# A change to a kernel

A Trainium2 kernel in raw Bass. Each change is traced through the code before it is run; then its result is given, and at the end why.

## The inputs

From the reference program:

~~~python
D_MODEL = 1024
BATCH = 1
SEQ = 256
DEPTH = 2
CTX_LEN = 256
GRID_W = 64
EPS = 1e-6
MLA_HEADS = 4
MLA_Q_RANK = 256
MLA_KV_RANK = 128
MLA_NOPE = 64
MLA_ROPE = 32
MLA_V = 64
ROPE_BASE = 10000.0
Q_BLOCK = 128
NA_HEADS = 4
NA_DIM = 64
NA_KR = 8
NA_KC = 16
ML_HEADS = 4
ML_QK = 64
ML_V = 128
ML_CHUNK = 128
N_EXPERTS = 16
D_EXPERT = 1024
EC_FACTOR = 2
MLA_W = MLA_HEADS * MLA_V
NA_W = NA_HEADS * NA_DIM
ML_W = ML_HEADS * ML_V
IN_SIZES = (MLA_Q_RANK, MLA_KV_RANK, MLA_ROPE,
            NA_W, NA_W, NA_W,
            ML_HEADS * ML_QK, ML_HEADS * ML_QK, ML_W, ML_W, 4 * ML_HEADS,
            3 * D_MODEL)
D_IN = sum(IN_SIZES)
kernel_name = 'hybrid_mla_natten_mlstm_ecmoe_diffusion'
_drawn_inputs = setup_inputs
def setup_inputs(seed: int = 0) -> dict:
    key = jax.random.key(seed)
    ks = iter(jax.random.split(key, 32))
    nrm = lambda shape, scale: jax.random.normal(next(ks), shape, jnp.float32) * scale
    L, D = DEPTH, D_MODEL
    f_bias = jnp.linspace(3.0, 6.0, ML_HEADS)
    gate_base = jnp.concatenate([jnp.zeros(ML_HEADS), f_bias, jnp.zeros(ML_HEADS), f_bias])
    return {
        'x': nrm((BATCH, SEQ, D), 1.0),
        'c': nrm((BATCH, D), 1.0),
        'ctx': nrm((BATCH, CTX_LEN, D), 1.0),
        'c_ctx': nrm((D,), 1.0),
        'w_mod': nrm((L, D, 6 * D), 0.5 * D ** -0.5),
        'b_mod': nrm((L, 6 * D), 0.02),
        'g_pre1': 1.0 + nrm((L, D), 0.02),
        'g_post1': 1.0 + nrm((L, D), 0.02),
        'g_pre2': 1.0 + nrm((L, D), 0.02),
        'g_post2': 1.0 + nrm((L, D), 0.02),
        'w_in': nrm((L, D, D_IN), D ** -0.5),
        'g_q': 1.0 + nrm((L, MLA_Q_RANK), 0.02),
        'g_kv': 1.0 + nrm((L, MLA_KV_RANK), 0.02),
        'w_uq': nrm((L, MLA_Q_RANK, MLA_HEADS, MLA_NOPE + MLA_ROPE), MLA_Q_RANK ** -0.5),
        'w_ukv': nrm((L, MLA_KV_RANK, MLA_HEADS, MLA_NOPE + MLA_V), MLA_KV_RANK ** -0.5),
        'rpb': nrm((L, NA_HEADS, 2 * NA_KR - 1, 2 * NA_KC - 1), 0.1),
        'b_ml_gates': gate_base + nrm((L, 4 * ML_HEADS), 0.1),
        'g_ml': 1.0 + nrm((L, ML_W), 0.02),
        'w_br_mla': nrm((L, MLA_W, D), MLA_W ** -0.5),
        'w_br_na': nrm((L, NA_W, D), NA_W ** -0.5),
        'w_br_ml': nrm((L, ML_W, D), ML_W ** -0.5),
        'w_out': nrm((L, D, D), D ** -0.5),
        'w_router': nrm((L, D, N_EXPERTS), D ** -0.5),
        'w_e1': nrm((L, N_EXPERTS, D, D_EXPERT), D ** -0.5),
        'w_e3': nrm((L, N_EXPERTS, D, D_EXPERT), D ** -0.5),
        'w_e2': nrm((L, N_EXPERTS, D_EXPERT, D), D_EXPERT ** -0.5),
    }
def setup_inputs(seed=0):
    import zlib
    import numpy as np
    out = dict(_drawn_inputs(seed))
    spreads = {}
    factors = {'g_post2': 3.091, 'g_q': 7.716, 'g_kv': 2.715, 'rpb': 5.281}
    for name, (base, spread) in spreads.items():
        noise = np.random.default_rng([zlib.crc32(name.encode()), seed]).standard_normal(out[name].shape)
        drawn = base * np.exp(spread * noise) if base else spread * noise
        out[name] = jnp.asarray(drawn.astype(out[name].dtype))
    for name, factor in factors.items():
        out[name] = (out[name] * factor).astype(out[name].dtype)
    return out
~~~

## The kernel

This version passes the check below. Parts that the changes do not touch are left out, as marked.

~~~python
from contextlib import ExitStack
import numpy as np
import concourse.bass as bass
from concourse import mybir
F32 = mybir.dt.float32
ALU = mybir.AluOpType
ACT = mybir.ActivationFunctionType
AX = mybir.AxisListType
P = 128
D = 1024
KD = D // P
CTX = 256
SEQ = 256
T = CTX + SEQ
# ... lines 15 to 17 left out
HEADS = 4
# ... lines 19 to 25 left out
N_EXP = 16
# ... lines 27 to 29 left out
SLOT = 2048
BLK = SLOT // KD
C_CQ, C_CKV, C_NQ, C_NK, C_NV = 0, 256, 416, 672, 928
C_MQ, C_MK, C_MV, C_MO, C_MG, C_BG = 1184, 1440, 1696, 2208, 2720, 2736
# ... lines 34 to 49 left out
        self.tq = slice(self.t0, T)
        self.nt = len(self.chunks)
        self.ns = len(self.streams)
# ... lines 53 to 58 left out
UNITS0, PAIRS0 = 32, 8
LAYER0 = dict(
    params_mg=16, params=64, wgp_ready=1, wuqr_ready=1, v_ones=1, rel_loaded=16 * 2 * HEADS, rel_ready=1,
    n1_rstd=4, n1_xn=4, n1_tr=KD, n1_lat=KD, n1_ctx=KD, n2_rstd=4, router_scaled=1, shift_ready=1, xt_lo=4, xt_hi=4, xt_act=5, xt_dve=3,
    abs_f=1, log1p=1, rows_ready=1, rows_tr=1, cols_ready=1, sc_ready=HEADS, e1_ready=4 * PAIRS0,
# ... lines 64 to 70 stand in the diff
    hid_ready=N_EXP, hid_tr=N_EXP, hidT_ready=N_EXP, y_taken=N_EXP + 1, y_parts=1,
    scattered=32, ya_added=25, post2_squared=5,
)
def before(name, l):
    return LAYER0[name] * l
# ... lines 76 to 82 left out
def weight_loads(layer):
# ... lines 84 to 103 left out
    loads += [("out", layer, nb) for nb in range(D // BLK)]
    return loads
def ring_loads(layer):
# ... lines 107 to 113 stand in the diff
def _assign_banks():
    turn = 0
# ... lines 116 to 131 left out
def pj_index(l, name):
    if l == 0 and name in FIRST_PROJECTIONS:
        return FIRST_PROJECTIONS.index(name)
    return l * len(PROJECTIONS) + ORDERS[l].index(name)
# ... lines 136 to 142 left out
BASE = []
_n = 0
# ... lines 145 to 155 stand in the diff
    for l in range(2):
        spare = [None] * len(ring_loads(l)) + [SPARE[l].get(j) for j in range(len(EXPERT_LOADS))]
# ... lines 158 to 164 left out
            SLOT_OF.append(slot)
            USE.append(count[slot])
# ... lines 167 to 182 stand in the diff
    return n % 2, 2, 5
def early_products(l, i):
    nu = len(Layer(l).units)
    if l:
        return 4 * max(2, 7 * EARLY * i // nu)
# ... lines 188 to 209 left out
def backbone(nc, x, c, ctx, c_ctx, w_mod, b_mod, g_pre1, g_post1, g_pre2, g_post2, w_in, g_q, g_kv, w_uq, w_ukv,
             rpb, b_ml_gates, g_ml, w_br_mla, w_br_na, w_br_ml, w_out, w_router, w_e1, w_e3, w_e2, rope, out):
    with ExitStack() as stack:
# ... lines 213 to 215 left out
        def sem(name):
            if name not in sems:
                sems[name] = stack.enter_context(nc.semaphore(name))
            return sems[name]
# ... lines 220 to 222 left out
        held = sb("held", SLOT)
        shared = sb("shared", 5120)
        row = [shared[:, 512 * i:512 * i + 512] for i in range(7)]
        mod_tmp, b_row, g_row = row[3:6]
# ... lines 227 to 230 left out
        mixer_consts = sb("mixer_consts", 2176)
# ... lines 232 to 242 left out
        vrow = sb("vrow", P)
        vcol = sb("vcol", 32)
        cT = sb("cT", KD, 32)
# ... lines 246 to 248 left out
        pick = sb("pick", 2, 32)
# ... lines 250 to 256 stand in the diff
            assert at + n <= ARENA, (at, dims)
            v = arena[:, at:at + n]
            if len(dims) == 1:
                return v
            names = "abcde"[:len(dims)]
            return v.rearrange(f"p ({' '.join(names)}) -> p {' '.join(names)}",
                               **{k: d for k, d in zip(names, dims)})
        hT = view(0, KD, T)
        mT = view(4096, HEADS, T)
# ... lines 266 to 274 left out
        sgo = view(14352, HEADS, T)
# ... lines 276 to 284 left out
        junk1 = view(19968, D)
# ... lines 286 to 292 left out
        krt = view(9728, 2, SEQ)
        kr_a, kr_b = (krt[64:96, b, :] for b in range(2))
        qrt = view(21520, HEADS, SEQ)
# ... lines 296 to 302 stand in the diff
        branches = [view(12304 + 4096 * b, SLOT).rearrange("p (k n) -> p k n", k=KD) for b in range(2)]
        merged = view(8192, KD, T)
        mod_acc = [view(20992, SLOT), view(18448, SLOT)]
        Ym = view(14336, 4, D)
        G1 = view(18432, 2, D)
# ... lines 308 to 313 left out
        Yg = view(12288, 2, D)
        Ya = view(14336, 4, D)
        sghs, hids, hidTs = ([view(18432 + 512 * b, 512), view(18432 + 256 * b, 256)] for b in range(3))
# ... lines 317 to 331 stand in the diff
        def token_quarters(l):
            n = L_TOKENS[l] // 2
            return [hT[:, 4 * kh:4 * kh + 4, T - L_TOKENS[l] + n * th:T - L_TOKENS[l] + n * th + n] for th in range(2) for kh in range(2)]
        def token_sums_of(l):
# ... lines 336 to 338 left out
            return [v.rearrange("p (k t) -> p k t", k=4) for v in (held[:, 0:1024], held[:, 1024:2048], wuq_flat)] + [A21]
# ... lines 340 to 346 stand in the diff
            v = w.rearrange("p (k n) -> p k n", k=KD)
            return [v[:, 4 * kh:4 * kh + 4, P * fh:P * fh + P] for kh in range(2) for fh in range(2)]
        ps = stack.enter_context(nc.psum_tensor("ps", [P, 8, 512], F32))
# ... lines 350 to 353 left out
        spare_slots = {"held": held[:, :], **{f"mix{i}": view(SLOT * i, SLOT) for i in range(4)},
                       "ctx_rows": X[:, 0:2, :].rearrange("p a d -> p (a d)"), "mixer_consts": mixer_consts[:, 0:SLOT],
                       "old_rows": shared[:, 1024:3072], "params": shared[:, 3072:5120],
                       "ya0": view(14336, SLOT), "ya1": view(16384, SLOT), "yg": view(12288, SLOT),
# ... lines 358 to 364 stand in the diff
            return sem(f"weights_landed_{SLOT_OF[n]}")
        maxima = nc.dram_tensor("maxima", [2, 2 * HEADS, T], F32)
        gates1 = nc.dram_tensor("gates1", [2, 2, D], F32)
# ... lines 368 to 371 left out
        def _(sp):
            for s, src in ((1, x), (0, ctx)):
                sp.dma_start(X[:, 2 * s:2 * s + 2, :], src.rearrange("a (c p) d -> p (a c) d", p=P)).then_inc(sem("x_loaded"), 16)
            def first_weights(half):
# ... lines 376 to 382 stand in the diff
                elif name == "held":
                    if l:
                        sp.wait_ge(used, expert_load(0, *EXPERT_LOADS[120]) + 1)
                    else:
                        sp.wait_ge(sem("mg_branch"), 24)
# ... lines 388 to 390 left out
                elif name == "mixer_consts" and l == 0:
                    sp.wait_ge(sem("mg_branch"), 24)
                elif name == "mixer_consts":
                    sp.wait_ge(sem("roped"), before("roped", l) + 1)
                    sp.wait_ge(sem("proj_ready"), pj_index(l, "v3") + 1)
# ... lines 396 to 401 left out
                elif name == "ya0":
                    if l:
                        sp.wait_ge(sem("merged"), before("merged", l) + KD)
# ... lines 405 to 421 left out
            for l in range(2):
                n_ring, n_expert = BASE[l], BASE[l] + len(ring_loads(l))
                for (kind, lw, *a), j in issue_order(l):
                    if kind == "mod4":
                        sp.wait_ge(sem("mg_branch"), 24)
# ... lines 427 to 432 left out
                    if kind == "gate1":
                        sp.wait_ge(sem("gates1_stored"), 48 if l else 32)
                        sp.wait_ge(sem("mg_branch"), before("mg_branch", l) + (16 if l else 24))
                        sp.wait_ge(sem("mod_summed"), 5 if l else 3)
                        for s in layers[l].streams:
                            sp.dma_start(G1[:, s, :], gates1[l, s:s + 1, :].to_broadcast([P, D])).then_inc(sem(f"gate1_landed_{s}"), 16)
                        continue
                    n = n_ring if j is None else n_expert + j
                    if kind == "branch":
# ... lines 442 to 449 left out
                        else:
                            sp.wait_ge(sem("mg_branch"), before("mg_branch", l) + 6 * (jp - 1))
                        cols = slice(jp * BLK, (jp + 1) * BLK)
                        for k0, w in ((0, w_br_mla), (2, w_br_na), (4, w_br_ml)):
                            k1 = k0 + w.shape[1] // P
# ... lines 455 to 490 left out
                sp.wait_ge(sem("x_post2"), before("x_post2", 1) + n_out + 1)
# ... lines 492 to 494 left out
        def _(pool):
# ... lines 496 to 500 left out
            def params(l):
# ... lines 502 to 507 left out
                    pool.dma_start(wuq[:, k, :, 0:QK], w_uq[l, k * P:(k + 1) * P, :, :]).then_inc(sem("params"), 16)
# ... lines 509 to 511 left out
                                   w_ukv[l, :, :, 64 * part:64 * part + 64]).then_inc(sem("params"), 16)
# ... lines 513 to 536 left out
            def mod_rows_load(o):
# ... lines 538 to 540 left out
                gains = {0: (None, g_pre1), 1: (g_post1, None), 2: (g_pre2, g_post2)}[g]
# ... lines 542 to 606 left out
                    pool.wait_ge(sem("x_post2"), 4)
# ... lines 608 to 614 left out
            def rope_weights(l):
                pool.wait_ge(sem("params"), before("params", l) + 64)
# ... lines 617 to 623 left out
                    pool.wait_ge(sem("x_post2"), 4)
# ... lines 625 to 665 left out
            def token_sums(l):
# ... lines 667 to 671 left out
                if l:
                    pool.wait_ge(sem("proj_ready"), pj_index(l, "kr_parts") + 1)
                pool.tensor_tensor(S1, A21, A22, ALU.add).then_inc(sem("token_sums"), 1)
                pool.wait_ge(sem("token_sums"), done_ + 1)
                subtract(S2, S1, A11).then_inc(sem("token_sums"), 1)
                if l == 0:
                    pool.wait_ge(sem("proj_ready"), pj_index(l, "q3") + 1)
                subtract(S3, A11, A21).then_inc(sem("token_sums"), 1)
                pool.wait_ge(sem("token_sums"), done_ + 3)
                if l == 0:
                    pool.wait_ge(sem("proj_ready"), pj_index(l, "v3") + 1)
# ... lines 683 to 689 stand in the diff
                load = gate_block(l, n)
                B11, B12, B21, B22 = quarters(w_slot(load))
                T1, T2, T4 = weight_sums_of(l, n)
                made = before("weight_sums", l) + 4 * n
                t1, t2, t3, t4 = (T1, B12, B11, "P5"), (T2, B22, T1, "P6"), (B12, B22, B12, None), (T4, B21, T2, "P4")
                pool.wait_ge(landed(load), 16 * USE[load])
                for i in which:
                    o, a, b, last_read = ((t1, t2, t3, t4) if n < EARLY else (t1, t2, t4, t3))[i]
                    if n and last_read:
                        pool.wait_ge(sem("products"), product_done(l, n - 1, last_read))
                    if i:
                        pool.wait_ge(sem("weight_sums"), made + i)
                    subtract(o, a, b).then_inc(sem("weight_sums"), 1)
            def gate_sums_made(l):
                token_sums(l)
                for n in range(1, BLOCKS):
                    if n == EARLY:
                        pool.wait_ge(sem("attn_v"), before("attn_v", l) + len(layers[l].units) // 2)
# ... lines 708 to 712 left out
            def router_weights(l):
                pool.wait_ge(sem("mg_branch"), before("mg_branch", l) + 24)
                pool.wait_ge(sem("router_loaded"), 64 * (l + 1))
                pool.wait_ge(sem("mod_col"), 6 if l else 3)
                pool.wait_ge(sem("proj_ready"), pj_index(l, "q3") + 1)
# ... lines 718 to 751 left out
        def _(pe):
            taken = [0]
            def next_slot():
                n = taken[0]
                taken[0] += 1
                pe.wait_ge(landed(n), 16 * USE[n])
                return w_slot(n)
# ... lines 759 to 845 left out
                mm.then_inc(sem("proj_ready"), 1)
                slot_done[0] += release
            def blk(w, n=BLK):
                return w[:, 0:KD * n].rearrange("p (k n) -> p k n", k=KD)
            def feature_major(l, name, w, j, tok, release):
                project(l, name, lambda b: b[:, tok],
                        [(w[:, k, j * P:(j + 1) * P], hT[:, k, tok]) for k in range(KD)], release)
# ... lines 853 to 855 left out
            for l, L in enumerate(layers):
                tq = L.tq
# ... lines 858 to 912 left out
                            mm.then_inc(sem("proj_ready"), 1)
# ... lines 914 to 943 left out
                    mm.then_inc(sem("proj_ready"), 1)
# ... lines 945 to 1053 left out
                pe.wait_ge(sem("proj_taken"), pj_index(l, "kr_parts") + 1)
# ... lines 1055 to 1057 left out
                pe.matmul(ps[96:128, PROJECTION_BANK[i], 0:SEQ], sum4_turned[:, :], kr_parts[:, CTX:T], start=True, stop=True)\
                    .then_inc(sem("proj_ready"), 1)
                pe.wait_ge(sem("proj_taken"), pj_index(l, "ckv") + 1)
                project(l, "ckv_sum", lambda b: b[:, :], [(ones[:, :], sq[:, 2, :])])
                pe.wait_ge(sem("proj_taken"), pj_index(l, "cq1") + 1)
                project(l, "cq_sum", lambda b: b[:, tq], [(ones[:, :], sq[:, k, tq]) for k in range(2)])
                def turn_heads(hs):
                    for h in hs:
                        if h >= 2:
                            pe.wait_ge(sem("hm_taken"), before("hm_taken", l) + h - 1)
                        for t in L.chunks:
                            mm = transpose(ps[:, 4 + h % 2, t * P:(t + 1) * P], hml[:, t, h, :], P)
                            if slot_done[0]:
# ... lines 1071 to 1094 stand in the diff
                    nkey = T if t >= 2 else CTX
                    if i >= 2:
# ... lines 1097 to 1112 left out
                def values(i):
# ... lines 1114 to 1117 left out
                    if i >= 4:
                        pe.wait_ge(sem("attn_o"), before("attn_o", l) + i // 2 - 1)
# ... lines 1120 to 1123 left out
                    mm.then_inc(sem("attn_v"), 1)
                def gate_matmul(n, p, k, w):
# ... lines 1126 to 1130 left out
                    early_ = n < EARLY
                    name = order_of(n)[p]
                    o, wt, at = dict(P1=(A, B11, A11), P2=(B, B21, A12), P6=(A, T2, S2), P5=(C, T1, S1), P7=(A, T3, S3),
# ... lines 1134 to 1140 stand in the diff
                            elif n >= EARLY + 2:
                                pe.wait_ge(sem("gate_added"), added_before(l, n - 1))
                        elif name == "P2":
                            if n and n != EARLY:
                                pe.wait_ge(sem("part_copied"), copied)
                        elif name == "P6":
                            pe.wait_ge(sem("token_sums"), tokens + 2)
                            pe.wait_ge(sem("weight_sums"), sums + 2)
                            pe.wait_ge(sem("part_copied"), copied + 1)
                        elif name == "P5":
                            pe.wait_ge(sem("weight_sums"), sums + 1)
                            if early_:
                                pe.wait_ge(sem("gate_added"), added + 1)
                            elif n > EARLY:
                                pe.wait_ge(sem("gate_added"), added - 2)
                        elif name == "P7":
                            pe.wait_ge(sem("token_sums"), tokens + 3)
                            pe.wait_ge(sem("weight_sums"), sums + (3 if early_ else 4))
                            pe.wait_ge(sem("part_copied"), copied + (2 if early_ else 3))
                        elif name == "P3":
                            pe.wait_ge(sem("token_sums"), tokens + 4)
                            pe.wait_ge(sem("part_copied"), copied + (3 if early_ else 2))
                        else:
                            pe.wait_ge(sem("weight_sums"), sums + (4 if early_ else 3))
                            pe.wait_ge(sem("gate_added"), added + (2 if early_ else 1))
# ... lines 1166 to 1168 left out
                    if k == 3:
                        mm.then_inc(sem("products"), 1)
# ... lines 1171 to 1199 left out
                pe.wait_ge(sem("attn_o"), before("attn_o", l) + nu // 2)
                pe.wait_ge(sem("proj_taken"), pj[0])
                pe.nop().then_inc(used, 1)
                def branch_product(u, wb):
                    jp, m, half = u // 6, u // 2 % 3, u % 2
                    cols = slice(half * P, (half + 1) * P)
                    k0, src = ((0, aT["mla"]), (2, aT["na"]), (4, mT))[m]
                    nk_ = 4 if m == 2 else 2
# ... lines 1208 to 1213 stand in the diff
                        mm = pe.matmul(ps[:, branch_bank(u), tq], wb[:, k0 + k, cols], src[:, k, tq],
                                       start=k == 0, stop=k == nk_ - 1)
                        if freed and k == nk_ - 2:
                            mm.then_inc(used, freed)
                    mm.then_inc(sem("mg_branch"), 1)
                    merge_mods(l, u)
                def seven_products(n, u, w, wb):
                    assert taken[0] - 1 == gate_block(l, n)
                    for p in range(7):
                        for k in range(4):
                            gate_matmul(n, p, k, w)
                        if LATE_ORDER[p] == "P3":
                            branch_product(u, wb)
                    branch_product(u + 1, wb)
                for jp in range(KD // 2):
                    wb = branches[jp % 2]
                    pe.wait_ge(sem(f"branch_landed_{jp % 2}"), 48 * (2 * l + jp // 2 + 1))
# ... lines 1231 to 1237 stand in the diff
                def spread_gate2():
# ... lines 1239 to 1245 left out
                pe.wait_ge(sem("merged"), before("merged", l) + KD)
# ... lines 1247 to 1332 left out
                mm.then_inc(sem("choice_tr"), 1)
# ... lines 1334 to 1337 left out
                mm.then_inc(sem("choice_tr"), 1)
# ... lines 1339 to 1368 left out
                def scatter(g):
                    pe.wait_ge(sem("y_taken"), before("y_taken", l) + (g + 1) * GROUP)
                    pe.wait_ge(sem("gt_ready"), before("gt_ready", l) + g + 1)
                    pe.wait_ge(sem("ya_added"), before("ya_added", l) + 1 + NB_ * g)
                    for o in range(NB_):
# ... lines 1374 to 1380 stand in the diff
                        si, c2, half = o // 4, (o // 2) % 2, o % 2
                        mm = pe.matmul(ps[:, final_bank(L, o), :], ident[:, :],
                                       Ya[:, 2 * L.streams[si] + c2, half * 512:(half + 1) * 512],
                                       start=True, stop=False, skip_group_check=True)
                def last_scatter():
                    for o in range(NB_):
                        si, c2, half = o // 4, (o // 2) % 2, o % 2
                        if o < 2:
                            pe.wait_ge(sem("y_taken"), before("y_taken", l) + N_EXP + half)
# ... lines 1390 to 1396 stand in the diff
                        if e % GROUP == 0 and m == 0:
# ... lines 1398 to 1466 left out
                        pe.wait_ge(sem("gt_ready"), before("gt_ready", l) + GROUPS)
# ... lines 1468 to 1483 left out
        def _(act):
# ... lines 1485 to 1487 left out
                ins.then_inc(sem("act_own"), 1)
                act.wait_ge(sem("act_own"), done[0])
            def copy(o, i):
                return act.activation(o, i, ACT.Copy)
# ... lines 1492 to 1501 left out
            def norm_stat(which, t, junk):
                own(act.activation(junk, X[:, t, :], ACT.Square, accum_out=stat[:, t:t + 1]))
                rstd(stat[:, t:t + 1], stat[:, t:t + 1], D).then_inc(sem(f"n{which}_rstd"), 1)
# ... lines 1505 to 1513 left out
            def bank(l, name):
                i = pj_index(l, name)
                assert i == pj[0]
                pj[0] += 1
                act.wait_ge(sem("proj_ready"), i + 1)
                return ps[:, PROJECTION_BANK[i], :]
            def took(ins):
                ins.then_inc(sem("proj_taken"), 1)
            def took_plain(o, i, func=ACT.Copy, scale=1.0):
                took(act.activation(o, i, func, scale=scale))
# ... lines 1524 to 1534 left out
            for l, L in enumerate(layers):
                tq, nt = L.tq, L.nt
# ... lines 1537 to 1616 left out
                act.wait_ge(sem("act_own"), done[0])
# ... lines 1618 to 1634 left out
                copy(kr_a, b[64:96, CTX:T])
                took(copy(kr_b, b[96:128, 0:SEQ]))
                for j, (name, n_) in ((1, ("ckv_sum", P)), (0, ("cq_sum", Q_RANK))):
                    b = bank(l, name)
# ... lines 1639 to 1646 stand in the diff
                    b = bank(l, f"q{h}")
                    act.activation(qT[0:QK, h, tq], b[0:QK, tq], ACT.Copy, scale=scale)
                    took_plain(qrt[64:96, h, :], b[QK:P, CTX:T], scale=scale)
                for hp in range(HEADS // 2):
                    b = bank(l, f"k{hp}")
                    copy(kT[0:64, 2 * hp, :], b[0:64, :])
# ... lines 1653 to 1662 stand in the diff
                    if i >= 2:
                        act.wait_ge(sem("attn_v"), before("attn_v", l) + i // 2)
                    copy(PT[i % 2][:, 0:n_], ps[:, 2 + i % 2, 0:n_]).then_inc(sem("attn_pt"), 1)
                half1, half2 = (slice(L.t0 + L_TOKENS[l] // 2 * i, L.t0 + L_TOKENS[l] // 2 * (i + 1)) for i in range(2))
                def part_copy(n, name, g0, g1):
# ... lines 1668 to 1672 left out
                    act.wait_ge(sem("products"), product_done(l, n, name))
                    copy(dst, src).then_inc(sem("part_copied"), 1)
                nu = len(L.units)
                for i in range(nu + 1):
# ... lines 1677 to 1683 left out
                    if i < nu:
                        for n, p in ended(l, i):
                            part_copy(n, EARLY_ORDER[p], early[2 * n], early[2 * n + 1])
                    if i >= 1:
                        pt_copy(i - 1)
                act.wait_ge(sem("attn_o"), before("attn_o", l) + nu // 2)
# ... lines 1690 to 1700 stand in the diff
                        act.wait_ge(sem("mg_used"), before("mg_used", l) + u - 1)
                        part_copy(n, "P5", s0, s1)
                        part_copy(n, "P6", s0, s1)
                        part_copy(n, "P4", s0, s1)
                        act.wait_ge(sem("gate_added"), added_before(l, n + 1))
                        act.activation(s0[:, tq], s0[:, tq], ACT.Sigmoid).then_inc(sem("mg_sig"), 1)
                    else:
                        act.activation(s0[:, tq], s0[:, tq], ACT.Sigmoid).then_inc(sem("mg_sig"), 1)
# ... lines 1709 to 1713 left out
                def gate2_taken(G):
                    for si, s in enumerate(L.streams):
                        for half in range(2):
                            act.wait_ge(sem("g2_ready"), before("g2_ready", l) + 2 * si + half + 1)
                            copy(G[:, s, 512 * half:512 * half + 512], ps[:, 4 + 2 * si + half, :]).then_inc(sem("g2_taken"), 1)
                def post_stat(which, t, y, junk):
                    own(act.activation(junk, y, ACT.Square, accum_out=stat[:, 40 + t:41 + t]))
                    rstd(stat[:, 40 + t:41 + t], stat[:, 40 + t:41 + t], D).then_inc(sem(f"post{which}_rstd"), 1)
                o = 0
                for j, t in enumerate(L.chunks):
# ... lines 1724 to 1735 left out
                    rstd(stat[:, 40 + t:41 + t], stat[:, 40 + t:41 + t], D).then_inc(sem("post1_rstd"), 1)
# ... lines 1737 to 1749 left out
                rstd(stat[:, tl:tl + 1], stat[:, tl:tl + 1], D).then_inc(sem("n2_rstd"), 1)
# ... lines 1751 to 1764 left out
                def gathered_ctx(g):
                    for k in range(KD):
# ... lines 1767 to 1772 left out
                        if i == 3:
# ... lines 1774 to 1780 stand in the diff
                for e in range(N_EXP + 1):
# ... lines 1782 to 1786 left out
                    if e:
                        act.wait_ge(sem("hid_tr"), before("hid_tr", l) + e)
                        copy(hidTs[l][:, 0:NW], ps[:, 2, 0:NW]).then_inc(sem("hidT_ready"), 1)
# ... lines 1790 to 1811 left out
                def post_last(j):
                    act.wait_ge(sem("scattered"), before("scattered", l) + 4 * L.ns * (GROUPS - 1) + 2 * (j + 1))
# ... lines 1814 to 1818 left out
                    rstd(at, at, D).then_inc(sem("post2_rstd"), 1)
                def post_halves(j):
                    t = L.chunks[j]
                    at, part = stat[:, 40 + t:41 + t], stat[:, 48 + j:49 + j]
                    for half in range(2):
                        act.wait_ge(sem("scattered"), before("scattered", l) + 4 * L.ns * (GROUPS - 1) + 2 * j + half + 1)
# ... lines 1825 to 1827 left out
                        if half == 0:
                            own(act.activation(part, part, ACT.Identity, bias=eps_t[:, 0:1], scale=1.0 / D))
                    own(act.activation(at, at, ACT.Ln, bias=part, scale=1.0 / D))
                    act.activation(at, at, ACT.Exp, scale=-0.5).then_inc(sem("post2_rstd"), 1)
                def stat_next(t):
                    act.wait_ge(sem("x_post2"), t + 1)
                    norm_stat(1, t, junk1)
                if l == 0:
                    post_halves(0)
                    post_last(1)
                    stat_next(0)
# ... lines 1839 to 1848 left out
        def _(dve):
# ... lines 1850 to 1914 left out
            for l, L in enumerate(layers):
                tq, nt = L.tq, L.nt
# ... lines 1917 to 2039 left out
                dve.tensor_tensor(hv, hv, rb, ALU.mult).then_inc(sem("hn_ready"), 1)
# ... lines 2041 to 2043 left out
                dve.wait_ge(sem("proj_taken"), pj_index(l, "kr") + 1)
# ... lines 2045 to 2049 left out
                dve.wait_ge(sem("proj_taken"), pj_index(l, "cq_sum") + 1)
# ... lines 2051 to 2056 left out
                for h in range(HEADS):
                    dve.wait_ge(sem("hm_tr"), before("hm_tr", l) + h + 1)
                    at = COL_GML + 4 * l + h
                    dve.tensor_scalar(mT[:, h, tq], ps[:, 4 + h % 2, tq], vcol[:, at:at + 1], None, ALU.mult)\
                        .then_inc(sem("hm_taken"), 1)
                dve.wait_ge(sem("hm_taken"), before("hm_taken", l) + HEADS)
                def gate_head(h):
# ... lines 2064 to 2077 stand in the diff
                    dve.wait_ge(sem("attn_score"), before("attn_score", l) + i + 1)
                    if kind == "na" and t >= 2:
# ... lines 2080 to 2091 left out
                def head(i):
                    kind, h, t = L.units[i]
                    dve.wait_ge(sem("attn_v"), before("attn_v", l) + i // 2 + 1)
# ... lines 2095 to 2097 left out
                    dve.tensor_copy(to, o).then_inc(sem("attn_o"), 1)
                half1, half2 = (slice(L.t0 + L_TOKENS[l] // 2 * i, L.t0 + L_TOKENS[l] // 2 * (i + 1)) for i in range(2))
                def gate_add(n, quarter, g0, g1):
                    A, B, C = (ps[:, b, 0:L_TOKENS[l] // 2] for b in product_banks(n))
                    early_ = n < EARLY
# ... lines 2103 to 2109 stand in the diff
                    if 1 <= i <= nu:
# ... lines 2111 to 2123 left out
                def gated(u):
# ... lines 2125 to 2127 left out
                    dve.wait_ge(sem("mg_sig"), before("mg_sig", l) + u + 1)
                    dve.wait_ge(sem("mg_branch"), before("mg_branch", l) + u + 1)
                    branch = ps[:, branch_bank(u), tq]
                    if m == 0:
                        dve.tensor_tensor(dst, sg[:, tq], branch, ALU.mult).then_inc(sem("mg_used"), 1)
                    else:
                        dve.tensor_tensor(sg[:, tq], sg[:, tq], branch, ALU.mult).then_inc(sem("mg_used"), 1)
                        dve.wait_ge(sem("mg_used"), before("mg_used", l) + u + 1)
                        ins = dve.tensor_tensor(dst, dst, sg[:, tq], ALU.add)
                        if m == 2:
                            ins.then_inc(sem("merged"), 1)
                            dve.wait_ge(sem("merged"), before("merged", l) + 2 * jp + half + 1)
# ... lines 2140 to 2146 left out
                for u in range(0, 24, 2):
                    if u < 6:
# ... lines 2149 to 2156 stand in the diff
                        gate_add(n, quarter, *g)
                    gated(u)
# ... lines 2159 to 2167 left out
                def post1(j, t):
# ... lines 2169 to 2171 left out
                    for nb in range(4):
# ... lines 2173 to 2182 left out
                        dve.tensor_tensor(Ym[:, t, cols], ps[:, o % 6, 0:BLK], G1[:, s, cols], ALU.mult).then_inc(sem("wo_taken"), 1)
# ... lines 2184 to 2231 left out
                dve.wait_ge(sem("choice_tr"), before("choice_tr", l) + 1)
# ... lines 2233 to 2240 left out
                dve.wait_ge(sem("choice_tr"), before("choice_tr", l) + 2)
# ... lines 2242 to 2272 left out
                        dve.wait_ge(sem("scattered"), before("scattered", l) + g * NB_ + (o + 1))
# ... lines 2274 to 2325 left out
                                                 op0=ALU.mult, op1=ALU.add).then_inc(sem("x_post2"), 1)
# ... lines 2327 to 2354 left out
def final_bank(L, o):
    si, c2, half = o // 4, (o // 2) % 2, o % 2
    return (post_bank(2 * si + c2) if L.ns == 2 else 4 + 2 * c2) + half
# ... lines 2358 to 2401 left out
~~~

## The check

Each version is built for the chip and then run in the instruction-level simulator with its race detector on. The run must end, and the outputs must be finite and agree with the reference within bounds. A version can fail by a data race, a semaphore race, a deadlock, NaN or inf, wrong values, a read of memory that it has not written, or a refusal by the build. The simulator fills memory that was never written with NaN and refuses most reads of bytes that still belong to an earlier tile.

## Change 1, to the kernel above

~~~diff
--- before.py
+++ after.py
@@ -64,7 +64,7 @@
     exp_done=4 * PAIRS0, p_ready=PAIRS0, num_ready=2 * PAIRS0, num_used=2 * PAIRS0, head_rstd=1, hn_ready=1,
     hm_tr=HEADS, mlstm_out=HEADS, hm_taken=HEADS, lowrank_ready=1, roped=1,
     attn_score=UNITS0, attn_max=UNITS0, attn_exp=UNITS0, attn_p=UNITS0, attn_tr=UNITS0, attn_pt=UNITS0,
-    attn_v=UNITS0 // 2, attn_o=UNITS0 // 2, weight_sums=48, products=84, part_copied=48, gate_added=45, token_sums=4, mg_sig=24, mg_branch=24, mg_used=24, merged=KD,
+    attn_v=UNITS0 // 2, attn_o=UNITS0 // 2, weight_sums=52, products=91, part_copied=54, gate_added=48, token_sums=4, mg_sig=24, mg_branch=24, mg_used=24, merged=KD,
     wo_ready=16, wo_squared=16, wo_taken=16, post1_summed=4, g2_ready=4, g2_taken=4, post1_rstd=4, post2_rstd=4,
     x_post1=4, x_post2=4, logit_parts=2, lgT_ready=2, logits=2, logits_used=4, lg_shift=1, lg_exp=1, choice_ready=2, choice_tr=2,
     hot_ready=16, rows_scaled=16, weighted=4, gathered=16, gt_tr=4, gt_ready=4, xs_lat=8, xs_ctx=8, silu=N_EXP,
@@ -107,7 +107,7 @@
     return [w for w in weight_loads(layer) if w[0] != "branch"]
 PROJECTIONS = ["gate_parts", "mq0", "gate_rows", "mq1", "mk0", "mk1", *(f"mv{h}{t}" for h in range(2) for t in range(4)),
       "nq0", "nq1", "nk0", "nk1", *(f"nv{t}" for t in range(4)), "ckv", "kr_parts", "cq0", "cq1", "kr", "ckv_sum", "cq_sum",
-      "mo0", "mo1", *(f"q{h}" for h in range(HEADS)), "k0", "k1", *(f"v{t}" for t in range(4)), "mo2", "mo3"]
+      "mo0", *(f"q{h}" for h in range(HEADS)), "k0", "k1", *(f"v{t}" for t in range(4)), "mo1"]
 FIRST_PROJECTIONS = ["gate_parts", "gate_rows", "mq0", "mq1", "mk0", "mk1"]
 ORDERS = [PROJECTIONS, ["mv00"] + [name for name in PROJECTIONS if name != "mv00"]]
 PROJECTION_BANK, BANK_USED_BY = [], []
@@ -145,11 +145,11 @@
 for _l in range(2):
     BASE.append(_n)
     _n += len(ring_loads(_l)) + len(EXPERT_LOADS)
-SPARE = [{2: "gains", 14: "yg", 17: "xst1", 20: "ya0", 23: "ya1", 56: "mix0", 72: "mix1", 88: "mix2", 104: "mix3", 120: "held", 136: "mixer_consts",
+SPARE = [{3: "gains", 26: "ctx_rows", 14: "yg", 17: "xst1", 20: "ya0", 23: "ya1", 56: "mix0", 72: "mix1", 88: "mix2", 104: "mix3", 120: "held", 136: "mixer_consts",
           40: "old_rows", 152: "params"},
          {2: "ctx_rows", 5: "mixer_consts", 8: "old_rows", 11: "ya0", 14: "mix0", 17: "yg", 20: "mix1", 23: "mix2",
-          26: "mix3", 29: "merged_end", 32: "ya1", 35: "gains", 38: "held", 41: "params"}]
-SPARE_ORDER = [[120, 56, 72, 88, 104, 20, 136], [23, 2, 14, 17, 152, 40], [2, 5, 38, 8, 11], [14, 20, 23, 26], [29, 32, 17, 35, 41]]
+          26: "mix3", 29: "merged_end", 32: "ya1", 35: "gains", 38: "held", 41: "params", 44: "xst1"}]
+SPARE_ORDER = [[120, 56, 72, 88, 104, 20, 136], [23, 3, 14, 17, 152, 40, 26], [2, 5, 38, 8, 11], [14, 20, 23, 26], [29, 32, 17, 35, 41, 44]]
 SLOT_OF, PREVIOUS, USE = [], [], []
 def _assign_slots():
     turn, last, count = 0, {}, {f"mix{i}": 2 for i in range(4)}
@@ -167,16 +167,19 @@
 _assign_slots()
 EARLY_ORDER = ("P1", "P2", "P6", "P5", "P7", "P3", "P4")
 LATE_ORDER = ("P1", "P2", "P5", "P6", "P3", "P4", "P7")
-EARLY, BLOCKS = 3, 12
+EARLY, BLOCKS = 4, 13
 L_TOKENS = (T, SEQ)
 def gate_block(l, n):
-    return BASE[l] + ring_loads(l).index(("in", l, C_BG + n % 3 * D + n // 3 * BLK, BLK))
+    n -= 1
+    return BASE[l] + ring_loads(l).index(("in", l, C_BG + n % 3 * D + n // 3 * BLK if n >= 0 else C_MO + BLK, BLK))
 def order_of(n):
     return EARLY_ORDER if n < EARLY else LATE_ORDER
 def product_done(l, n, name):
     return before("products", l) + 7 * n + 1 + order_of(n).index(name)
 def added_before(l, n):
     return before("gate_added", l) + (3 * n if n <= EARLY else 3 * EARLY + 4 * (n - EARLY))
+def copied_before(l, n):
+    return before("part_copied", l) + 4 * n + (2 if n >= EARLY else 0)
 def product_banks(n):
     if n < EARLY:
         return ((6, 7, 7), (7, 6, 6))[n % 2]
@@ -250,7 +253,7 @@
         eps_t = sb("eps_t", 1)
         stat = sb("stat", 64)
         top8 = sb("top8", 8)
-        ARENA = 23568
+        ARENA = 24080
         arena = sb("arena", ARENA)
         def view(at, *dims):
             n = int(np.prod(dims))
@@ -296,7 +299,7 @@
         nq = view(18448, 2, T)
         nk = view(19472, 2, T)
         nv = view(20496, 4, HEADS * 64)
-        early = [view(at, T) for at in (10240, 10752, 11264, 11776, 21520, 22032)]
+        early = [view(at, T) for at in (10240, 10752, 11264, 11776, 21520, 22032, 22544, 23568)]
         BT = view(8192, HEADS, 6, GRID_W)
         Pa = [view(14352 + 512 * b, T) for b in range(2)]
         PT = [view(15376 + 512 * b, T) for b in range(2)]
@@ -317,15 +320,16 @@
         G2s = [view(8192, 2, D), view(7168, 2, D)]
         junk2 = view(18432, D)
         diag = view(19456, 4, P)
-        aff = view(22016, 4, N_EXP)
+        router_place = view(22016, SLOT)
+        aff = vrow[:, 0:64].rearrange("p (a e) -> p a e", a=4)
         lg = view(22080, 4, N_EXP)
         affT = view(22144, SEQ)
         lgT = view(22400, T)
         wk = [view(22400 + 256 * b, SEQ) for b in range(2)]
-        GT = view(22400, 2, SEQ)
+        GTs = [view(19968, 2, SEQ), cT.rearrange("p (s k) e -> p s (k e)", s=1)]
         msk = view(22912, SEQ)
         csum = view(23168, SEQ)
-        pmT = view(23424, 2, 32)
+        pmT = vrow[:, 64:128].rearrange("p (c r) -> p c r", c=2)
         shl = view(23488, 2, N_EXP)
         wrs = wuq_flat[:, 0:512].rearrange("p (s k e) -> p s k e", s=2, k=KD)
         wsh = wuq_flat[:, 512:768].rearrange("p (s k e) -> p s k e", s=2, k=KD)
@@ -340,7 +344,7 @@
         def weight_sums_of(l, n):
             if l:
                 return [mT[:, :, 0:P], mT[:, :, P:2 * P], view(6144, 4, T)[:, :, 0:P]]
-            places = mixer_consts[:, 1152:1664], view(9728 if n < EARLY else 23040, 512), mod_tmp
+            places = mixer_consts[:, 1152:1664], view(9728 if n < EARLY else 23056, 512), mod_tmp
             return [v.rearrange("p (k n) -> p k n", k=4) for v in places]
         sg_m = [view(14352 + 512 * b, T) for b in range(4)]
         def quarters(w):
@@ -358,7 +362,9 @@
                        "xst1": view(10240, SLOT), "merged_end": view(10240, SLOT), "gains": view(19968, SLOT)}
         def w_slot(n):
             s = SLOT_OF[n]
-            if s == "gains" and n < BASE[1]:
+            if (n >= BASE[1], s) in ((False, "ctx_rows"), (True, "xst1")):
+                return router_place
+            if (n >= BASE[1], s) == (False, "gains"):
                 return G1.rearrange("p s d -> p (s d)")
             return spare_slots[s] if isinstance(s, str) else ring[:, s, :]
         def landed(n):
@@ -376,7 +382,9 @@
                 sp.dma_start(first_w[half], w_in[0, half * D // 2:(half + 1) * D // 2, C_MQ:C_MV].rearrange("(k p) n -> p k n", p=P))\
                     .then_inc(sem(f"first_landed_{half}"), 16)
             def spare_free(l, name):
-                if name[:3] == "mix" and name[3:].isdigit():
+                if (l, name) in ((0, "ctx_rows"), (1, "xst1")):
+                    sp.wait_ge(sem("choice_tr"), before("choice_tr", l) + 2)
+                elif name[:3] == "mix" and name[3:].isdigit():
                     sp.wait_ge(sem("mg_branch"), before("mg_branch", l) + 24)
                     if l == 0:
                         sp.wait_ge(sem("mod_part"), 3 * KD + 4 + int(name[3:]) + 1)
@@ -683,7 +691,7 @@
                     pool.wait_ge(sem("roped"), 1)
                 weight_sums(l, 0, (0, 1))
                 if l == 0:
-                    pool.wait_ge(sem("proj_ready"), pj_index(l, "mo3") + 1)
+                    pool.wait_ge(sem("proj_ready"), pj_index(l, "mo1") + 1)
                 subtract(S4, A12, S2).then_inc(sem("token_sums"), 1)
                 weight_sums(l, 0, (2, 3))
             def weight_sums(l, n, which=range(4)):
@@ -1071,24 +1079,21 @@
                                 mm.then_inc(used, slot_done[0])
                                 slot_done[0] = 0
                         mm.then_inc(sem("hm_tr"), 1)
-                w = blk(next_slot())
-                for j in range(2):
-                    feature_major(l, f"mo{j}", w, j, tq, j == 1)
-                    if j == 0:
-                        pe.wait_ge(sem("hn_ready"), before("hn_ready", l) + 1)
-                        turn_heads((0, 1))
-                turn_heads((2, 3))
+                w_mo = blk(next_slot())
+                feature_major(l, "mo0", w_mo, 0, tq, False)
+                pe.wait_ge(sem("hn_ready"), before("hn_ready", l) + 1)
+                turn_heads((0, 1))
                 pe.wait_ge(sem("lowrank_ready"), before("lowrank_ready", l) + 1)
                 pe.wait_ge(sem("wuqr_ready"), before("wuqr_ready", l) + 1)
                 for h in range(HEADS):
+                    if h == 2:
+                        turn_heads((2, 3))
                     project(l, f"q{h}", lambda b: b[:, tq], [(wuq[:, k, h, :], cq[:, k, tq]) for k in range(2)])
                 for hp in range(HEADS // 2):
                     project(l, f"k{hp}", lambda b: b[:, :], [(wukv[:, 0, hp * P:(hp + 1) * P], ckv[:, :])])
                 for t in range(4):
                     project(l, f"v{t}", lambda b: b[:, 0:256], [(ckv[:, t * P:(t + 1) * P], wukv[:, 1, :])])
-                w = blk(next_slot())
-                for j in range(2):
-                    feature_major(l, f"mo{2 + j}", w, j, tq, j == 1)
+                feature_major(l, "mo1", w_mo, 1, tq, True)
                 last_projection = pj[0]
                 def score(i):
                     kind, h, t = L.units[i]
@@ -1134,7 +1139,7 @@
                                      P3=(C, B22, S4), P4=(A if early_ else B, T4, A22))[name]
                     if k == 0:
                         sums, tokens = before("weight_sums", l) + 4 * n, before("token_sums", l)
-                        copied, added = before("part_copied", l) + 4 * n, added_before(l, n)
+                        copied, added = copied_before(l, n), added_before(l, n)
                         if name == "P1":
                             if 0 < n < EARLY:
                                 pe.wait_ge(sem("gate_added"), added)
@@ -1208,6 +1213,8 @@
                     freed = 0
                     if u >= 2:
                         pe.wait_ge(sem("mg_used"), before("mg_used", l) + u - 1)
+                    if u == 4:
+                        pe.wait_ge(sem("mlstm_out"), before("mlstm_out", l) + HEADS)
                     for k in range(nk_):
                         if k == nk_ - 2 and half:
                             freed = (1 if jp else 0) + mods_done(l, u)
@@ -1231,7 +1238,7 @@
                     for m in range(3):
                         u = 6 * jp + 2 * m
                         if jp:
-                            seven_products(u // 2, u, next_slot(), wb)
+                            seven_products(u // 2 + 1, u, next_slot(), wb)
                         else:
                             branch_product(u, wb)
                             branch_product(u + 1, wb)
@@ -1374,7 +1381,7 @@
                         si, c2, half = o // 4, (o // 2) % 2, o % 2
                         if o >= 4:
                             pe.wait_ge(sem("ya_added"), before("ya_added", l) + NB_ * g + (o - 4 + 2))
-                        pe.matmul(ps[:, 4 + o % 4, :], GT[:, si, c2 * P:(c2 + 1) * P], Yg[:, si, half * 512:(half + 1) * 512],
+                        pe.matmul(ps[:, 4 + o % 4, :], GTs[l][:, si, c2 * P:(c2 + 1) * P], Yg[:, si, half * 512:(half + 1) * 512],
                                   start=True, stop=True).then_inc(sem("scattered"), 1)
                 def sums_into_banks(os):
                     for o in os:
@@ -1390,7 +1397,7 @@
                             pe.wait_ge(sem("y_half"), 2 * l + half + 1)
                         if o == 7:
                             sums_into_banks((7,))
-                        pe.matmul(ps[:, final_bank(L, o), :], GT[:, si, c2 * P:(c2 + 1) * P], Yg[:, si, half * 512:(half + 1) * 512],
+                        pe.matmul(ps[:, final_bank(L, o), :], GTs[l][:, si, c2 * P:(c2 + 1) * P], Yg[:, si, half * 512:(half + 1) * 512],
                                   start=False, stop=True, skip_group_check=True).then_inc(sem("scattered"), 1)
                 def expert_in(e, m):
                     for q in range(4):
@@ -1639,8 +1646,7 @@
                     cols = tq if j == 0 else slice(0, T)
                     own(act.activation(rs2[j][:, cols], b[:, cols], ACT.Ln, bias=eps_t[:, 0:1], scale=1.0 / n_))
                     took(act.activation(rs2[j][:, cols], rs2[j][:, cols], ACT.Exp, scale=-0.5))
-                for h in range(2):
-                    took_plain(sgo[:, h, tq], bank(l, f"mo{h}")[:, tq], ACT.Sigmoid)
+                took_plain(sgo[:, 0, tq], bank(l, "mo0")[:, tq], ACT.Sigmoid)
                 scale = float(np.float32(QK) ** np.float32(-0.5))
                 act.wait_ge(sem("hm_tr"), before("hm_tr", l) + HEADS)
                 for h in range(HEADS):
@@ -1653,10 +1659,9 @@
                     took_plain(kT[0:64, 2 * hp + 1, :], b[64:128, :])
                 for t in range(4):
                     took_plain(vM[:, t, :], bank(l, f"v{t}")[:, 0:256])
-                for h in range(2, HEADS):
-                    took_plain(sgo[:, h, tq], bank(l, f"mo{h}")[:, tq], ACT.Sigmoid)
+                took_plain(sgo[:, 1, tq], bank(l, "mo1")[:, tq], ACT.Sigmoid)
                 exp_ln()
-                act.wait_ge(sem("mlstm_out"), before("mlstm_out", l) + HEADS)
+                act.wait_ge(sem("mlstm_out"), before("mlstm_out", l) + 2)
                 def pt_copy(i):
                     n_ = T if L.units[i][2] >= 2 else CTX
                     act.wait_ge(sem("attn_tr"), before("attn_tr", l) + i + 1)
@@ -1690,11 +1695,14 @@
                 act.wait_ge(sem("gate_added"), before("gate_added", l) + 3 * EARLY)
                 act.wait_ge(sem("part_copied"), before("part_copied", l) + 4 * EARLY)
                 for u in range(24):
-                    n, s0, s1 = u // 2, sg_m[u % 4], sg_m[(u + 1) % 4]
+                    n, s0, s1 = u // 2 + 1, sg_m[u % 4], sg_m[(u + 1) % 4]
                     if n < EARLY:
                         if u >= 4:
                             act.wait_ge(sem("mg_used"), before("mg_used", l) + u - 2)
-                        act.activation(s0[:, tq], early[u][:, tq], ACT.Sigmoid).then_inc(sem("mg_sig"), 1)
+                        act.activation(s0[:, tq], early[2 + u][:, tq], ACT.Sigmoid).then_inc(sem("mg_sig"), 1)
+                        if u == 1:
+                            for j in range(2):
+                                act.activation(early[j][:, tq], early[j][:, tq], ACT.Sigmoid).then_inc(sem("part_copied"), 1)
                     elif u % 2 == 0:
                         act.wait_ge(sem("mg_used"), before("mg_used", l) + u - 2)
                         part_copy(n, "P1", s0, s1)
@@ -1774,7 +1782,7 @@
                             ins.then_inc(sem("xs_ctx"), 1)
                 def gates_turned(g):
                     act.wait_ge(sem("gt_tr"), before("gt_tr", l) + g + 1)
-                    copy(GT[:, 0:L.ns, :], ps[:, 4, 0:256 * L.ns].rearrange("p (s t) -> p s t", s=L.ns)).then_inc(sem("gt_ready"), 1)
+                    copy(GTs[l][:, 0:L.ns, :], ps[:, 4, 0:256 * L.ns].rearrange("p (s t) -> p s t", s=L.ns)).then_inc(sem("gt_ready"), 1)
                 scale_rows(0)
                 if L.ns == 2:
                     gathered_ctx(0)
@@ -2064,14 +2072,12 @@
                     dve.wait_ge(sem("proj_taken"), pj_index(l, f"mo{h}") + 1)
                     dve.tensor_tensor(mT[:, h, tq], mT[:, h, tq], sgo[:, h, tq], ALU.mult).then_inc(sem("mlstm_out"), 1)
                 gate_head(0)
-                gate_head(1)
                 dve.wait_ge(sem("proj_taken"), pj_index(l, "q3") + 1)
                 ql = qT[64:96, :, CTX:T]
                 own(dve.tensor_tensor(ql, ql, heads(cos), ALU.mult))
                 own(dve.tensor_tensor(qrt[64:96, :, :], qrt[64:96, :, :], heads(sin), ALU.mult))
                 dve.tensor_tensor(ql, ql, qrt[64:96, :, :], ALU.add).then_inc(sem("roped"), 1)
-                gate_head(2)
-                gate_head(3)
+                gate_head(1)
                 def row_max(i):
                     kind, h, t = L.units[i]
                     n_ = T if t >= 2 else CTX
@@ -2103,7 +2109,7 @@
                     last, src, dst, copied = dict(C11=("P2", B, g0[:, half1], 1), C12=("P3", C, g1[:, half1], 2 if early_ else 3),
                                                   C22=("P7", A, g1[:, half2], 3), C21=("P7", A, g0[:, half2], 4))[quarter]
                     dve.wait_ge(sem("products"), product_done(l, n, last))
-                    dve.wait_ge(sem("part_copied"), before("part_copied", l) + 4 * n + copied)
+                    dve.wait_ge(sem("part_copied"), copied_before(l, n) + copied)
                     dve.tensor_tensor(dst, src, dst, ALU.add).then_inc(sem("gate_added"), 1)
                 nu = len(L.units)
                 for i in range(nu + 3):
@@ -2149,8 +2155,11 @@
                         for v in (u, u + 1):
                             gated(v)
                             mods(v)
+                        for h in range(2, HEADS) if u == 0 else ():
+                            dve.wait_ge(sem("part_copied"), before("part_copied", l) + 4 * EARLY + h - 1)
+                            dve.tensor_tensor(mT[:, h, tq], mT[:, h, tq], early[h - 2][:, tq], ALU.mult).then_inc(sem("mlstm_out"), 1)
                         continue
-                    n, g = u // 2, (sg_m[u % 4], sg_m[(u + 1) % 4])
+                    n, g = u // 2 + 1, (sg_m[u % 4], sg_m[(u + 1) % 4])
                     gate_add(n, "C11", *g)
                     mods(u)
                     for quarter in ("C12", "C22", "C21"):
~~~

### Trace

1. Hunks in order.
- LAYER0: weight_sums 52, products 91, part_copied 54, gate_added 48.
- PROJECTIONS: mo2 and mo3 go, mo1 moves last.
- SPARE: layer 0 load 3 replaces load 2 in "gains" and load 26 gets "ctx_rows"; layer 1 load 44 gets "xst1".
- EARLY 4, BLOCKS 13; gate_block shifted; new copied_before.
- ARENA 24080; early grows to eight views.
- router_place; aff and pmT in vrow; GTs at 19968 or in cT.
- Late T2 moves to 23056; w_slot and spare_free get new cases; the S4 wait names mo1.
- PE: mo0, heads 0 and 1, q0, q1, heads 2 and 3, the rest, mo1. u == 4 waits on mlstm_out.
- seven_products gets u // 2 + 1. ACT sigmoids early[0] and early[1]. DVE gates heads 2 and 3 at u = 0. The ACT wait on mlstm_out falls to +2.

2. Counts. weight_sums is 4·13 = 52 and products is 7·13 = 91. part_copied is 4·4 early, 2 sigmoids and 9·4 late, or 54. gate_added is 3·4 + 4·9 = 48. All four match LAYER0.

3. Block numbering. gate_block(l, 0) gives C_MO + BLK, columns 2464 to 2719, the former mo2/mo3 weights. Block 1 gives C_BG. At u = 0..5, n = 1, 1, 2, 2, 3, 3, all below EARLY, and early[2 + u] reads entries 2 to 7. At u = 6, n = 4; at u = 23, n = 12. PE, ACT and DVE use the same `u // 2 + 1`, so every block is consumed once.

4. Does block 0 give heads 2 and 3? quarters puts fh = 0 at columns 0..127 and fh = 1 at 128..255. gate_add sends C11 and C21 to g0, C12 and C22 to g1. Thus early[0] is head 2 and early[1] is head 3, matching `early[h - 2]`.

5. Can a part_copied wait pass on the wrong increment? Only ACT increments it. Block 3 ends at 16, the sigmoids make 17 and 18, and block 4 starts from copied_before = 16 + 2 = 18. DVE waits 4·4 + h − 1, which is 17 for h = 2 and 18 for h = 3. The count is exact.

6. Does the gating cycle? ACT issues sigmoids u = 0, 1, then the pair, with no mg_used wait before u = 4. DVE runs gated(0) and gated(1), then the two multiplies, raising mlstm_out to 4. PE runs branches 0 to 3 and waits for 4 only at `u == 4`. Its waits at u = 2 and 3 need mg_used 1 and 2, which come before the multiplies. No printed cycle exists. Some of the SP waits before branch loads are left out.

7. Is mT read half gated? Branches 0 to 3 take aT; m = 2 first occurs at u = 4, behind `mlstm_out + HEADS`. In layer 1, weight_sums_of writes mT columns 0..255, while tq is 256..511. This closes.

8. sgo. The ACT wait of +2 covers heads 0 and 1 at 14352..15376. Heads 2 and 3 of sgo are no longer written or read, so PT at 15376 and up meets no pending reader there. Pa overlaps heads 0 and 1 only, and DVE issues both gate_heads before its attention code.

9. PE reorder. ACT waits for hm_tr + 4 before taking q0, and PE now reaches heads 2 and 3 only after projecting q0 and q1. That needs both q banks free without q0 being taken. cq_sum and mo0 are taken by ACT before its hm_tr wait, so an alternation of even two banks suffices. The body of _assign_banks is left out. DVE takes heads 0 and 1 before PE needs h ≥ 2, via `hm_taken + h - 1`. This closes on the printed waits.

10. hT. In layer 0, S4 overwrites A21, which is part of hT. mo1 is the final reader by projection and is last on PE; the pool waits for mo1 + 1. The roles of A21 in later products are none: the visible table names A11, A12, A22 and the sums.

11. The mo slot. Its release moves from mo1-before-heads to mo1-last, leaving slot_done at 1 as mo3 did before. No next_slot stands between, so nothing on PE needs a newly loaded slot there.

12. Space. early[6] is 22544..23056, late T2 is 23056..23568 and early[7] is 23568..24080, equal to ARENA. router_place is 22016..24064, inside ARENA. The total of SBUF cannot be formed from the print; growth is 512 floats, or 2 KiB per partition.

13. mod_acc[0] is 20992..23040 and meets early[4], early[5] and early[6]. These are now read at u = 2, 3 and 4; formerly the last such read was at u = 5. DVE issues mods(v) after gated(v), which waits on mg_sig, so the reads moved only earlier. merged overlaps early[0] from 10240, its k = 4 column, written at jp = 2, u = 12, after the multiplies at u = 0.

14. What lived at 22544..23056 during attention? The view list there is left out. The former end 23568 shows that something up to 1024 floats stood there, possibly an attention operand. The pool waits for all of attn_v before using late T2, so 23056 is guarded. early[6] is written by the part copies of block 3, near the end of the early schedule, with ACT behind earlier attn_v waits. Whether that covers the operand depends on the unit order, also left out. This stays open.

15. router_place against router scratch. aff and pmT, which could outlive the choice, moved out: 64 + 64 floats fill vrow's 128. lg, affT, lgT, wk, msk, csum and shl remain. SP waits for choice_tr + 2, after both transposes. The DVE reads following that are mostly left out; those named there would use pmT. The slot semaphores stay one per name: ctx_rows goes from layer 0 router_place to the layer 1 real place, xst1 the reverse, and w_slot selects both correctly.

16. GTs. In layer 0, hidT ends at 19968 and GT takes 19968..20480. The layer 0 "gains" slot is 18432..20480, so load 3 shares those bytes. It would be an early load of expert 0; scatter needs GT only after a group. The position of gates_turned(0) is left out. In layer 1, "gains" is 19968..22016, and GT sits in cT instead: 8·32 = 256 floats equals one SEQ. The rearrangement splits s = 1 and merges contiguous k and e. The modulation products that read cT on PE precede the gate transposes there, and the Trainium skill's TensorE page says matmuls complete in program order.

17. Weighing. The counters, indices, orderings and new addresses agree. The riskiest new access is the ACT write of early[6] at 22544, followed by GT at 19968 beside load 3; a fault in either would be a data race, but no printed line shows one. The deferred head gating is closed by `pe.wait_ge(sem("mlstm_out"), before("mlstm_out", l) + HEADS)`. The forecast is a pass.

Verdict before the run: it passes the check (chance of passing: 66 in 100).

### Result

The version failed with a data race.

~~~text
RaceCondition: Single-core race (core 0)
WRITE(arena) without proper synchronization with prior op READ(arena) which is PE instruction #2399, but this WRITE is only synchronized with PE instructions through #2397.
Prior Instruction I-5140 :  PE Matmult out=[dt.float32@ps_set+512:[[4096, 128], [1, 512]]] in=[dt.float32@arena_set+13824:[[24080, 128], [1, 512]], dt.float32@arena_set+20224:[[24080, 128], [1, 128]]] start_tensor_calc=False stop_tensor_calc=True tile_size=(128, 128) tile_position=(0, 0)  update:S[scattered]++1
Current Instruction I-9549 : ACT Activation wait:S[x_post2]>=1 out=[dt.float32@arena_set+19968:[[24080, 128], [1, 1024]], dt.float32@stat_set:[[64, 128], [1, 1]]] in=[dt.float32@X_set:[[4096, 128], [1, 1024]], 0, 1, 0] func=ActivationFunctionType.Square  update:S[act_own]++1
~~~

## Trying a fix

The message sets an ACT `Square` writing `arena` 19968 to 20991 against a PE matmul reading 20224 and 13824. The write is `norm_stat(1, t, junk1)` in `stat_next(0)`. The read is `last_scatter` at o = 5: `GTs[0][:, 1, 0:P]` is 19968 + 256, and `Yg[:, 1, 512:1024]` is 12288 + 1536. The change moved layer 0's GT from 22400 into `junk1`'s bytes. Before `stat_next(0)`, ACT's last printed scatter wait, `post_last(1)`, counts `2 * (j + 1)` = 4 final scatters, o = 0 to 3, and `x_post2` >= 1 adds only one finished chunk. This matches the bound #2397, two matmuls before #2399. Scatters 4 to 7 still read GT's second half. A repair can hold the first `junk1` write until all eight final scatters are complete. A wait in `stat_next` keeps the new GT place and guards every later call.

~~~diff
--- before.py
+++ after.py
@@ -1839,4 +1839,5 @@
                     act.activation(at, at, ACT.Exp, scale=-0.5).then_inc(sem("post2_rstd"), 1)
                 def stat_next(t):
+                    act.wait_ge(sem("scattered"), before("scattered", l) + 4 * L.ns * GROUPS)
                     act.wait_ge(sem("x_post2"), t + 1)
                     norm_stat(1, t, junk1)
~~~

The new wait counts all 4 * 2 scatters of every group, layer 0's total of 32, so no GT read remains when `junk1` is written. It cannot close a cycle in `last_scatter`: PE waits there only for o < 2, and `post_last(1)` already needs o = 3. No address or count changes. The remaining risk is a fault hidden behind this one, in layer 1's use of `early[6]`, `cT` or `xst1`; layer 0's expert work has apparently run clean. Chance of passing: 82 in 100.

The patched version passed the check.

The run confirms that no race remains in the simulator; the patched version was not run on a chip. The patch cures the fault, and the order is needed in full, since scatters 4 to 7 all read GT inside `junk1`. It gives up the overlap of `stat_next(0)`'s squares with those scatters and keeps the whole change.

## Why change 1 failed

Two views of the arena may share floats only if each use of one, reads and writes alike, is ordered before the next write of the other, by a wait, an explicit drain, a chain of waits or the order of one engine where that suffices. In the kernel before the change `GT` stood at 22400..22912, clear of `junk1` at 19968..20992, so address alone protected it and `stat_next` needed no wait on the scatters. A chip can be harmed: the Trainium skill's architecture page calls unsynchronised concurrent access to the same memory a real hazard, and squares overwriting GT would corrupt the scatter for stream 1.

The trace in hindsight. Step 16 is where the trace failed. It computed "GT takes 19968..20480" and compared that only with hidT, which ends there, and with load 3 in the gains slot. The view list prints `junk1 = view(19968, D)` at the very same start, and no step visited it. The view list gave the overlap before any run, and the printed lines of `post_last` and `stat_next` show no wait for o = 4..7. Some lines inside `post_halves` and `post_last`, and DVE's lines leading to the first `x_post2`, are left out; the message shows that they add no such order.

Step 17 then wrote "no printed line shows one" about the GT place, which is false. It named GT at 19968 as risky but for the wrong neighbour. Step 13 is also loose: early[6] is a new overlap with `mod_acc[0]`, read at u = 4, so "the reads moved only earlier" holds for early[4] and early[5] alone. Steps 14 and 16 left early[6] and load 3 as possible faults; the patched version keeps both, and no race was reported there.

To carry over. When a buffer moves inside a hand-laid arena, compare its new range with every printed view, scratch outputs such as `junk1` included, and for each overlap check that the earlier reads and writes are ordered before the first new write, up to the code that starts the next layer.
